# A change to a kernel

A Trainium2 kernel in raw Bass. Each change is traced through the code before it is run; then its result is given, and at the end why.

## The inputs

From the reference program:

~~~python
D_MODEL = 1024
BATCH = 1
SEQ = 256
DEPTH = 2
A_HEADS = 4
A_DK = 128
A_DV = 128
A_KD = A_HEADS * A_DK
A_WIDTH = A_HEADS * A_DV
A_CHUNK = 64
B_Q_HEADS = 8
B_KV_HEADS = 2
B_HEAD_DIM = 64
B_WIDTH = B_Q_HEADS * B_HEAD_DIM
B_KV_WIDTH = B_KV_HEADS * B_HEAD_DIM
WINDOW = 128
ROPE_DIM = B_HEAD_DIM // 4
ROPE_THETA = 500000.0
AB_IN_WIDTH = 2 * A_KD + 2 * A_WIDTH + B_WIDTH + 2 * B_KV_WIDTH
AB_OUT_WIDTH = A_WIDTH + B_WIDTH
POOL_WINDOWS = (2, 4, 8, 16)
POOL_GROUPS = 4
POOL_GROUP = D_MODEL // POOL_GROUPS
D_FF = 2816
CONV_WIDTH = 3
N_EVEN = (DEPTH + 1) // 2
N_ODD = DEPTH // 2
ALPHA = (2.0 * DEPTH) ** 0.25
BETA = (8.0 * DEPTH) ** -0.25
LN_EPS = 1e-5
RMS_EPS = 1e-6
F32 = jnp.float32
GRID_W = 64
CTX_LEN = 256
H_M = 4
DH_M = 128
M_W = H_M * DH_M
H_A = 8
H_KV = 2
DH_A = 64
A_Q = H_A * DH_A
A_KV = H_KV * DH_A
GQA_GROUP = H_A // H_KV
WIN_BLOCK = 128
ROPE_THETA_2 = 10000.0
AB_WIDTHS = (M_W, M_W, M_W, M_W, 4 * H_M, A_Q, A_KV, A_KV)
MIX_W = M_W + A_Q
H_C = 4
def setup_inputs(seed=0):
    out = dict(first_inputs(seed))
    for name, value in second_inputs(seed + 1).items():
        if name != "x":
            out[name + "_2"] = value
    return out
def setup_inputs(seed=0):
    import zlib
    import numpy as np
    out = dict(_drawn_inputs(seed))
    spreads = {}
    factors = {'ada_b': 2.78,
     'hgrn_norm_g': 8.0,
     'attn_sinks': 8.0,
     'pool_scale': 8.0,
     'ffn_conv_b': 8.0,
     'b_mod_2': 6.262,
     'ab_norm_w_2': 8.0,
     'ab_sink_2': 8.0,
     'gla_gate_up_2': 3.499,
     'gla_gate_b_2': 2.741,
     'gla_norm_w_2': 8.0,
     'peer_wq_2': 7.605,
     'peer_keys_2': 7.685,
     'peer_u_2': 8.0,
     'peer_v_2': 7.586}
    for name, (base, spread) in spreads.items():
        noise = np.random.default_rng([zlib.crc32(name.encode()), seed]).standard_normal(out[name].shape)
        drawn = base * np.exp(spread * noise) if base else spread * noise
        out[name] = __import__('jax').numpy.asarray(drawn.astype(out[name].dtype))
    for name, factor in factors.items():
        out[name] = (out[name] * factor).astype(out[name].dtype)
    return out
~~~

## The kernel

This version passes the check below. Parts that the changes do not touch are left out, as marked.

~~~python
from contextlib import ExitStack
import numpy as np
import concourse.bass as bass
from concourse import mybir
from concourse.alu_op_type import AluOpType as ALU
ACT = mybir.ActivationFunctionType
AX = mybir.AxisListType
F32 = mybir.dt.float32
I32 = mybir.dt.int32
U32 = mybir.dt.uint32
BF16 = mybir.dt.bfloat16
F32R = mybir.dt.float32r
P = 128
D = 1024
KD = D // P
T = 256
NT = T // P
# ... lines 18 to 21 left out
A_HEADS, A_DIM, GQA = 8, 64, 4
# ... lines 23 to 393 left out
def modulation(nc, name, c, weights, bias, mods, ident):
# ... lines 395 to 397 left out
    with Stage(nc, name) as st:
# ... lines 399 to 407 left out
        with nc.Block() as block:
# ... lines 409 to 419 left out
            def _(pe):
# ... lines 421 to 434 left out
                for m in range(6 * KD):
                    ins = nc.tensor.transpose(cols[:, m, :], rows[:, m // 4, m % 4 * P:(m % 4 + 1) * P], ident[0:n, 0:n])
# ... lines 437 to 473 left out
class Conditioning:
    GROUPS = 6 * D // 512
    RING, ROWS = 2, 2
    def __init__(self, nc, st, name, c, weights, bias, mods, ident, acc, cols):
        self.nc, self.weights, self.bias, self.mods, self.ident, self.n = nc, weights, bias, mods, ident, c.shape[2]
# ... lines 479 to 508 left out
    def turn(self, pe, g):
        pe.wait_ge(self.s_row, g + 1)
        for m in range(4 * g, 4 * g + 4):
            ins = self.nc.tensor.transpose(self.cols[:, m, :], self.rows[:, g % self.ROWS, m % 4 * P:(m % 4 + 1) * P],
                                           self.ident[0:self.n, 0:self.n])
# ... lines 514 to 801 left out
                                     stop=(c % per_head == per_head - 1)).then_inc(s_mean, 1)
            @block.vector
            def _(dve):
                step = Steps(dve, s_step)
                for h in range(heads):
                    dve.wait_ge(s_mean, (h // in_bank + 1) * in_bank * per_head)
                    step.link(nc.vector.tensor_scalar(rstd[:, h, :], acc[:, h, :], 1.0 / per_head, eps, ALU.mult, ALU.add))
                    step.done(nc.vector.reciprocal(rstd[:, h, :], rstd[:, h, :]))
                for c in range(chunks):
                    nc.vector.scalar_tensor_tensor(y[:, c, :], o[:, c, :], weight(c), gate[:, c, :],
                                                   ALU.mult, ALU.mult).then_inc(s_weighted, 1)
                dve.wait_ge(s_root, 1)
                for c in range(chunks):
                    dve.wait_ge(s_weighted, c + 1)
                    nc.vector.tensor_tensor(y[:, c, :], y[:, c, :], rstd[:, c // per_head, :], ALU.mult)
def rope(nc, name, qk, perm_t, cos, sin):
    with Stage(nc, name) as st:
        chunks = qk.shape[1]
        acc = st.ps("acc", [P, chunks + 1, T])
        turned = st.sb("turned", [P, chunks, T])
        s_perm, s_turned, s_cos = st.sem("perm"), st.sem("turned"), st.sem("cos")
        with nc.Block() as block:
            @block.tensor
            def _(pe):
                for c in range(chunks):
                    nc.tensor.matmul(acc[:, c, :], perm_t, qk[:, c, :], start=True, stop=True).then_inc(s_perm, 1)
            @block.vector
            def _(dve):
                dve.wait_ge(s_perm, chunks)
                nc.vector.tensor_tensor(turned[:], acc[:, 0:chunks, :], over(sin, chunks), ALU.mult).then_inc(s_turned, 1)
                nc.vector.tensor_tensor(qk, qk, over(cos, chunks), ALU.mult).then_inc(s_cos, 1)
                dve.wait_ge(s_turned, 1)
                dve.wait_ge(s_cos, 1)
                nc.vector.tensor_tensor(qk, qk, turned[:], ALU.add)
def rope_tables(nc, name, positions, inv_freq, cos, sin):
    with Stage(nc, name) as st:
        pos, ang, turns, cosine = st.sb("pos", [P, T]), st.sb("ang", [P, T]), st.sb("turns", [P, T]), st.sb("cosine", [P, T])
        s_step = st.sem("step")
        with nc.Block() as block:
            @block.vector
            def _(dve):
                step = Steps(dve, s_step)
                step.link(nc.vector.tensor_copy(pos[:], positions))
                step.link(nc.vector.tensor_scalar(ang[:], pos[:], inv_freq, None, ALU.mult))
                step.link(nc.vector.tensor_scalar(turns[:], ang[:], float(0.5 / np.pi), ROUND, ALU.mult, ALU.add))
                step.link(nc.vector.tensor_scalar(turns[:], turns[:], ROUND, None, ALU.subtract))
                for part in (EVEN_PI_1, EVEN_PI_2, EVEN_PI_3):
                    step.link(nc.vector.scalar_tensor_tensor(ang[:], turns[:], -float(part), ang[:], ALU.mult, ALU.add))
                step.link(nc.vector.tensor_scalar(cosine[:], ang[:], float(np.pi / 2), None, ALU.add))
                step.link(nc.vector.tensor_scalar(turns[:], cosine[:], float(np.pi), float(-2 * np.pi), ALU.is_gt, ALU.mult))
                step.link(nc.vector.tensor_tensor(cosine[:], cosine[:], turns[:], ALU.add))
                for a in (ang, cosine):
                    step.link(nc.vector.tensor_scalar(a[:], a[:], 3.1415925, -3.1415925, ALU.min, ALU.max))
            @block.scalar
            def _(act):
                act.wait_ge(s_step, 12)
                nc.scalar.activation(sin, ang[:], ACT.Sin)
                nc.scalar.activation(cos, cosine[:], ACT.Sin)
def attention(nc, name, tiles, keys, sinks, o, ident):
    with Stage(nc, name) as st:
        pair = 2
        scores = st.ps("scores", [P, 2, pair, 512])
        turned = st.ps("turned", [P, pair, 4, P])
        values, back = st.ps("values", [P, 512]), st.ps("back", [P, GQA, P])
        p, pt = st.sb("p", [P, 2, pair, 512]), st.sb("pt", [P, 2, pair, 4, P])
        m, minus_m = st.sb("m", [P, 2, pair]), st.sb("minus_m", [P, 2, pair])
        sink, denom = st.sb("sink", [P, 3, pair]), st.sb("denom", [P, 3, pair])
        o_tok = st.sb("o_tok", [P, 2, P])
        wide = st.sb("wide", [P, 2, keys.shape[1]])
        s_zero, s_wide = st.sem("zero"), st.sem("wide")
        (s_scores, s_step, s_arg, s_exp, s_turned, s_pt, s_values, s_div, s_o, s_back, s_out) = (
            st.sem(n) for n in ("scores", "step", "arg", "exp", "turned", "pt", "values", "div", "o", "back", "out"))
        per_tile = A_HEADS // pair
        items = [(i, g, c) for i in range(len(tiles)) for g in range(2) for c in range(0, GQA, pair)]
        EXPS = pair + 1
        steps = range(-1, len(items) + 4)
        live = lambda n: 0 <= n < len(items)
        with nc.Block() as block:
            @block.tensor
            def _(pe):
# ... lines 882 to 889 stand in the diff
                        ins = nc.tensor.matmul(scores[:, n % 2, c, 0:ks], q(first + c), wide[:, g, 0:ks], start=True, stop=True)
                    ins.then_inc(s_scores, 1)
                def turn(n):
                    vs = tiles[items[n][0]][2]
                    pe.wait_ge(s_exp, EXPS * (n + 1))
                    if n >= 1:
                        pe.wait_ge(s_pt, n)
                    for c in range(pair):
                        for j in range(len(vs)):
                            ins = nc.tensor.transpose(turned[:, c, j, :], p[:, n % 2, c, j * P:(j + 1) * P], ident)
                    ins.then_inc(s_turned, 1)
                def value(n):
                    i, g, first = items[n]
                    vs = tiles[i][2]
                    pe.wait_ge(s_pt, n + 1)
                    if n >= 1:
                        pe.wait_ge(s_o, n)
                    for c in range(pair):
                        for j, v in enumerate(vs):
                            ins = nc.tensor.matmul(values[:, c * A_DIM:(c + 1) * A_DIM], pt[:, n % 2, c, j, :], v[:, g, :],
                                                   start=(j == 0), stop=(j == len(vs) - 1))
                    ins.then_inc(s_values, 1)
                def features_first(n):
                    pe.wait_ge(s_o, n + 1)
# ... lines 914 to 923 stand in the diff
                nc.vector.memset(wide[:], 0.0).then_inc(s_zero, 1)
                dve.wait_ge(s_zero, 1)
                for g in range(2):
                    rows = slice(g * A_DIM, (g + 1) * A_DIM)
                    nc.vector.tensor_copy(wide[rows, g, :], keys[rows]).then_inc(s_wide, 1)
                def maximum(n):
                    i, g, first = items[n]
                    q, ks, vs, mask, cols = tiles[i]
                    w, b = len(vs) * P, n % 2
                    sk = sinks[:, g * GQA + first:g * GQA + first + pair]
                    dve.wait_ge(s_scores, n + 1)
                    if mask is not None:
                        if n >= 2:
                            dve.wait_ge(s_turned, n - 1)
                        step.link(nc.vector.scalar_tensor_tensor(p[:, b, :, 0:w], scores[:, b, :, 0:w], A_DIM ** -0.5,
                                                                 over(mask, pair), ALU.mult, ALU.add))
                    src = scores if mask is None else p
                    step.link(nc.vector.tensor_reduce(m[:, b], src[:, b, :, 0:w], AX.X, ALU.max))
                    step.link(nc.vector.scalar_tensor_tensor(m[:, b], m[:, b], A_DIM ** -0.5 if mask is None else 1.0, sk,
                                                             ALU.mult, ALU.max))
                    if n >= 2:
                        dve.wait_ge(s_exp, EXPS * (n - 1))
                    nc.vector.tensor_scalar(minus_m[:, b], m[:, b], -1.0, None, ALU.mult).then_inc(s_arg, 1)
                    nc.vector.tensor_tensor(sink[:, n % 3], sk, m[:, b], ALU.subtract).then_inc(s_arg, 1)
                def divide(n):
                    b = n % 3
                    dve.wait_ge(s_exp, EXPS * (n + 1))
                    nc.vector.tensor_tensor(denom[:, b], denom[:, b], sink[:, b], ALU.add).then_inc(s_div, 1)
                    dve.wait_ge(s_div, 2 * n + 1)
                    nc.vector.reciprocal(denom[:, b], denom[:, b]).then_inc(s_div, 1)
                    dve.wait_ge(s_div, 2 * n + 2)
                    dve.wait_ge(s_values, n + 1)
                    if n >= 2:
                        dve.wait_ge(s_back, n - 1)
                    nc.vector.tensor_tensor(o_tok[:, n % 2].rearrange("p (c e) -> p c e", c=pair),
                                            values[:, 0:pair * A_DIM].rearrange("p (c e) -> p c e", c=pair),
                                            bcast(denom[:, b], A_DIM), ALU.mult).then_inc(s_o, 1)
                for n in steps:
                    for work, item in ((maximum, n), (divide, n - 2)):
                        if live(item):
                            work(item)
            @block.scalar
            def _(act):
                def exponentials(n):
                    mask, w, b = tiles[items[n][0]][3], len(tiles[items[n][0]][2]) * P, n % 2
                    act.wait_ge(s_arg, 2 * n + 2)
                    if n >= 2:
                        act.wait_ge(s_turned, n - 1)
                    if n >= 3:
                        act.wait_ge(s_o, n - 2)
                    src, scale = (scores, A_DIM ** -0.5) if mask is None else (p, 1.0)
                    for c in range(pair):
                        nc.scalar.activation(p[:, b, c, 0:w], src[:, b, c, 0:w], ACT.Exp, bias=minus_m[:, b, c:c + 1],
                                             scale=scale, accum_out=denom[:, n % 3, c:c + 1]).then_inc(s_exp, 1)
                    nc.scalar.activation(sink[:, n % 3], sink[:, n % 3], ACT.Exp).then_inc(s_exp, 1)
                def copy(n):
                    vs = tiles[items[n][0]][2]
                    act.wait_ge(s_turned, n + 1)
                    if n >= 2:
                        act.wait_ge(s_values, n - 1)
                    nc.scalar.activation(pt[:, n % 2, :, 0:len(vs), :], turned[:, :, 0:len(vs), :], ACT.Copy).then_inc(s_pt, 1)
                def store_tile(n):
                    if n % per_tile == per_tile - 1:
                        act.wait_ge(s_back, n + 1)
                        nc.scalar.activation(o[:, :, tiles[items[n][0]][4]], back[:], ACT.Copy).then_inc(s_out, 1)
                for n in steps:
                    for work, item in ((exponentials, n), (copy, n - 1), (store_tile, n - 3)):
                        if live(item):
                            work(item)
def pool_mixer(nc, name, h, w_pool, scale, inv_count_dram, x, gate):
    with Stage(nc, name) as st:
        pad = max(POOL_WINDOWS)
        a, b = st.sb("a", [P, KD, pad + T]), st.sb("b", [P, KD, pad + T])
        w = st.sb("w", [P, KD, 2, P])
        inv_count = st.sb("inv_count", [P, len(POOL_WINDOWS), T])
        gs = st.sb("gs", [P, KD])
        acc = st.ps("acc", [P, KD, T])
        s_counts, s_loaded, s_step, s_summed = st.sem("counts"), st.sem("loaded"), st.sem("step"), st.sem("summed")
        with nc.Block() as block:
            @block.sync
# ... lines 1004 to 1035 left out
def log_sigmoid_rows(nc, name, h, w_gates, gate_b, rows, u_cols, ident):
    with Stage(nc, name) as st:
# ... lines 1038 to 1044 left out
        s_wide, s_summed, s_step, s_act, s_u, s_cols = (st.sem(n) for n in ("wide", "summed", "step", "act", "u", "cols"))
        with nc.Block() as block:
            @block.tensor
            def _(pe):
                pe.wait_ge(s_wide, 2)
# ... lines 1050 to 1054 left out
                for d in range(2):
                    for i in range(4):
                        ins = nc.tensor.transpose(cols[:, d, i, :], u[d][:, i * P:(i + 1) * P], ident[0:H, 0:H])
                ins.then_inc(s_cols, 1)
            @block.vector
            def _(dve):
                step = Steps(dve, s_step)
                nc.vector.memset(w_wide[:], 0.0).then_inc(s_wide, 1)
                dve.wait_ge(s_wide, 1)
                nc.vector.tensor_copy(w_wide[:, :, :, 0:H], w_gates[:].rearrange("p k (n c) -> p k n c", n=4)).then_inc(s_wide, 1)
# ... lines 1065 to 1261 left out
def best16(nc, step, groups):
    for values, rest, out, where in groups:
        step.done(nc.vector.max(out[:, 0:8], values))
    step.wait()
    for values, rest, out, where in groups:
        step.done(nc.vector.max_index(where[:, 0:8], out[:, 0:8], values))
        step.done(nc.vector.match_replace(rest, out[:, 0:8], values, float(-3.4e38)))
    step.wait()
    for values, rest, out, where in groups:
        step.done(nc.vector.max(out[:, 8:16], rest))
    step.wait()
    for values, rest, out, where in groups:
        step.done(nc.vector.max_index(where[:, 8:16], out[:, 8:16], rest))
    step.wait()
def best_keys(nc, name, ahead, pair, keys_dram, top, index):
    with Stage(nc, name) as st:
# ... lines 1278 to 1284 left out
        acc, scores = st.ps("acc", [P, 4, 512]), st.ps("scores", [P, 2, 512])
        s_keys, s_hi, s_lo, s_used, s_taken, s_scores, s_copied, s_step, s_best = (
            st.sem(n) for n in ("keys", "hi", "lo", "used", "taken", "scores", "copied", "step", "best"))
        SLOTS, BANKS = 4, 2
        with nc.Block() as block:
# ... lines 1290 to 1294 left out
            def _(pe):
# ... lines 1296 to 1303 left out
                def score(m, slot):
                    pe.wait_ge(s_taken, m + 1 + SLOTS)
                    pe.wait_ge(s_copied, m + 1)
                    for tile in range(tiles):
                        ins = nc.tensor.matmul(scores[:, slot % 2, tile * N_KEYS:(tile + 1) * N_KEYS], q[:, slot, tile * P:(tile + 1) * P],
# ... lines 1309 to 1318 left out
            def _(act):
# ... lines 1320 to 1329 left out
                def copy(m, slot):
                    act.wait_ge(s_scores, m + 1 + SLOTS)
                    act.wait_ge(s_best, m + 1)
                    nc.scalar.activation(s[:, slot].rearrange("p i k -> p (i k)"), scores[:, slot % 2, 0:t],
# ... lines 1334 to 1362 left out
def token_rows(nc, name, h, rows, ident):
    with Stage(nc, name) as st:
# ... lines 1365 to 1367 left out
        with nc.Block() as block:
            @block.tensor
            def _(pe):
                for i in range(tiles):
                    if i >= 2:
                        pe.wait_ge(s_taken, i - 1)
                    for k in range(KD):
                        ins = nc.tensor.transpose(acc[:, i % 2, k, :], h[:, k, i * P:(i + 1) * P], ident)
# ... lines 1376 to 1381 left out
def fetched_experts(nc, name, rows, top, where, uv_rows, x, gate, iota, ident, upcoming=None):
    with Stage(nc, name) as st:
# ... lines 1384 to 1402 left out
        if upcoming:
            beside = Conditioning(nc, st, "next", *upcoming, ident, turned.rearrange("p (b k) c -> p b (k c)", b=2),
# ... lines 1405 to 1408 left out
        with nc.Block() as block:
# ... lines 1410 to 1424 left out
            def _(dve):
# ... lines 1426 to 1486 left out
                def scores(b, side):
# ... lines 1488 to 1505 left out
                for b in range(batches):
                    if b % per_tile == 0:
                        side = select(b // per_tile + 1) if b // per_tile + 1 < tiles else iter(())
                    scores(b, side)
# ... lines 1510 to 1516 left out
            def _(act):
# ... lines 1518 to 1524 left out
                def spread(b):
                    i = b // per_tile
                    act.wait_ge(s_weighted, b + 1)
                    for e in range(b % per_tile * batch, (b % per_tile + 1) * batch):
# ... lines 1529 to 1531 left out
                        nc.scalar.activation(diag[:, n % dring, :], ident, ACT.Copy, scale=gelu[:, i, e:e + 1]).then_inc(s_diag, 1)
# ... lines 1533 to 1559 left out
            def _(pe):
                def turn(i):
# ... lines 1562 to 1566 left out
                    for k in range(KD):
                        ins = nc.tensor.transpose(turned[:, k, :], out[:, k * P:(k + 1) * P], ident)
# ... lines 1569 to 1594 left out
def peer(nc, name, x, norm, mods, cols, w_q, keys_dram, uv_rows, iota, ident, upcoming=None):
    with Stage(nc, name) as st:
# ... lines 1597 to 1600 left out
        with Stage(nc, name + "_pick") as sel:
            pair = sel.sb("hi", [P, KD, t], F32R), sel.sb("lo", [P, KD, t], F32R)
            ahead = Ahead(nc, sel, "wq", w_q)
            with Stage(nc, name + "_in") as tmp:
                h = tmp.sb("h", [P, KD, t])
                layer_norm(nc, name + "_norm", x, h, *norm, Next(h, pair, mods, 3 * KD, cols, ahead))
                token_rows(nc, name + "_rows", h, rows, ident)
            best_keys(nc, name + "_keys", ahead, pair, keys_dram, top, where)
        fetched_experts(nc, name + "_fetch", rows, top, where, uv_rows, x, mods[:, 5 * KD:, cols[0]:], iota, ident, upcoming)
# ... lines 1610 to 1613 left out
CONSTANTS = [("ones", P), ("mean_of_p", P), ("mean_of_d", P), ("ident", P), ("iota", P)]
# ... lines 1615 to 1621 left out
def first_block(nc, d, x, vec, con):
    with Stage(nc, "first") as blk:
# ... lines 1624 to 1631 left out
        modulation(nc, "mod0", c, d["ada_w"][0], ada_b(0), mods, con("ident"))
# ... lines 1633 to 1640 left out
        modulation(nc, "mod1", c, d["ada_w"][1], ada_b(1), mods, con("ident"))
# ... lines 1642 to 1676 left out
def even_mixer(nc, d, ahead, h, x, mods, vec, con):
    with Stage(nc, "mixer") as mix:
# ... lines 1679 to 1697 left out
        with Stage(nc, "swa") as st:
# ... lines 1699 to 1701 left out
            values = [v[:, i, 4 * P:5 * P].rearrange("p (g e) -> p g e", g=2) for i in range(NT)]
            attention(nc, "swa_attention",
                      [(lambda c: qk[:, c, 0:P], P, values[0:1], mask[:, P:2 * P], slice(0, P)),
                       (lambda c: qk[:, c, P:2 * P], 2 * P, values, mask[:], slice(P, 2 * P))],
                      qk[:, GQA, :], vec("sinks"), cat[:, H:, :], con("ident"))
# ... lines 1707 to 1710 left out
def second_block(nc, d, x, out, vec, con):
    with Stage(nc, "second") as blk:
# ... lines 1713 to 1719 left out
        before = vec("ln_g")[:, 3 * KD:4 * KD], vec("ln_b")[:, 3 * KD:4 * KD]
        def peer_layer(layer, x, cols, upcoming=None):
            peer(nc, f"peer{layer}", x, (*ln(layer, 0), con("mean_of_d")), mods[layer], cols, d["peer_wq"][layer],
                 d["peer_keys"][layer], d[f"peer_uv{layer}"], con("iota"), con("ident"), upcoming)
        modulation(nc, "mod20", c, d["w_mod"][0], bias(0), mods[0], con("ident"))
# ... lines 1725 to 1751 left out
def mixer_ab(nc, d, ahead, h, pair, x, mods, vec, con):
    lat = slice(T, 2 * T)
    with Stage(nc, "mixab") as mix:
# ... lines 1755 to 1758 left out
        with Stage(nc, "mlstm") as st:
# ... lines 1760 to 1769 left out
            log_sigmoid_rows(nc, "gate_rows", h, w_gates, gate_b, rows, u_cols, con("ident"))
# ... lines 1771 to 1773 left out
        with Stage(nc, "window") as st:
            rope(nc, "rope2", qk[:, :, lat], perm[:], tables[:, 0, :], tables[:, 1, :])
            values = [v[:, i, 4 * P:5 * P].rearrange("p (g e) -> p g e", g=2) for i in range(2 * NT)]
            tiles = [(lambda c, a=i * P: qk[:, c, a:a + P], 2 * T if i >= NT else T,
                      values if i >= NT else values[0:NT], mask[:, i - NT, :] if i >= NT else None, slice(i * P, (i + 1) * P))
                     for i in range(2 * NT)]
            attention(nc, "window_attention", tiles, qk[:, GQA, :], vec("sinks_2"), cat[:, H:, :], con("ident"))
# ... lines 1781 to 1784 left out
def mixer_c(nc, d, ahead, h, pair, x, mods, vec, con):
    lat = slice(T, 2 * T)
    with Stage(nc, "mixc") as mix:
        gate = mix.sb("gate", [P, KD, T])
        o = mix.sb("o", [P, KD, T])
        with Stage(nc, "gla") as st:
# ... lines 1791 to 1823 left out
            with Stage(nc, "scores") as sc:
# ... lines 1825 to 1959 left out
~~~

## The check

Each version is built for the chip and then run in the instruction-level simulator with its race detector on. The run must end, and the outputs must be finite and agree with the reference within bounds. A version can fail by a data race, a semaphore race, a deadlock, NaN or inf, wrong values, a read of memory that it has not written, or a refusal by the build. The simulator fills memory that was never written with NaN and refuses most reads of bytes that still belong to an earlier tile.

## Change 1, to the kernel above

~~~diff
--- before.py
+++ after.py
@@ -882,8 +882,6 @@
                 def score(n):
                     i, g, first = items[n]
                     q, ks, vs, mask, cols = tiles[i]
-                    if n == 0:
-                        pe.wait_ge(s_wide, 2)
                     if n >= 2:
                         pe.wait_ge(s_exp, EXPS * (n - 1))
                     for c in range(pair):
@@ -914,10 +912,12 @@
                     if n % per_tile == 0 and n:
                         pe.wait_ge(s_out, n // per_tile)
                     nc.tensor.transpose(back[:, n % per_tile, :], o_tok[:, n % 2, :], ident).then_inc(s_back, 1)
+                pe.wait_ge(s_wide, 2)
                 for n in steps:
                     for work, item in ((score, n + 1), (turn, n), (value, n - 1), (features_first, n - 2)):
                         if live(item):
                             work(item)
+                    nc.tensor.matmul(values[:, P:P + T], ident, wide[:, 0, 0:T], start=True, stop=True)
             @block.vector
             def _(dve):
                 step = Steps(dve, s_step)
~~~

### Trace

1. Hunk 1 removes from `score` the lines `if n == 0:` and `pe.wait_ge(s_wide, 2)`. Hunk 2 adds `pe.wait_ge(s_wide, 2)` before the tensor queue's loop over `steps`, and adds at the end of every trip `nc.tensor.matmul(values[:, P:P + T], ident, wide[:, 0, 0:T], start=True, stop=True)`. It touches the PSUM tensor `values` (one bank, 512 fp32), columns 128 to 383, and the SBUF tensors `ident` and `wide`; it carries no semaphore increment.

2. The moved wait. `steps` is `range(-1, len(items) + 4)`, and its first trip, n = -1, runs `score(0)` as the first work; turn(-1), value(-2) and features_first(-3) are not live. The old wait stood at the head of `score(0)`, so it was already the first instruction of the queue. `s_wide` receives two increments, from the two `tensor_copy` calls, which follow `dve.wait_ge(s_zero, 1)`. Nothing changes in order, and each later read of `wide` follows on the same queue. This hunk closes.

3. Operand check. `ident` is [128,128], `wide` is [P, 2, keys.shape[1]]. In `even_mixer` keys are `qk[:, GQA, :]` of width T = 256; in `mixer_ab` the width is 512 (keys reach 2T). `wide[:, 0, 0:256]` is in bounds in both. The output has 256 columns, 128..383 of 512, inside one bank of 2 KiB. The memset writes all of `wide` before `s_zero`, so bytes are written. Legal on size.

4. Who else uses the bank of `values`? `value(n)` writes columns 0..127 by `values[:, c * A_DIM:(c + 1) * A_DIM]`, and `divide(n)` on the vector engine reads `values[:, 0:pair * A_DIM]`, columns 0..127. The bytes differ from the added matmul's, but the bank and all four quadrants are the same. The Trainium skill's PSUM page states that a TensorE write and a VectorE read in one bank and quadrant at once collide even at disjoint columns, and that guarding must be by bank and quadrant.

5. Is the added matmul ordered against that read? The passing code guards value writes with `pe.wait_ge(s_o, n)` in `value(n)`, since `divide(n-1)` increments `s_o` after its read. Trip n of the tensor queue runs score(n+1), turn(n), value(n-1), features_first(n-2), then the added matmul.
Trip -1: score(0), added matmul. No reader of values has run or can run, as `divide(0)` waits `s_values >= 1`.
Trip 0: score(1), turn(0), added matmul; still none.
Trip 1: score(2), turn(1), value(0) with `s_values` to 1, features_first(-1) not live, added matmul. `divide(0)` waits `s_values >= 1`, and then reads `values`. The added matmul is issued directly after value(0), with no wait between. So from `s_values` = 1 the vector engine may read the bank while PE writes columns 128..383.

6. Does another wait put them apart? `divide(0)` also waits `s_exp >= 3` and its own `s_div`; none depends on the added matmul, which increments nothing. The next PE wait after it, in trip 2, is `s_exp` or `s_turned`-related, and lies behind the matmul. In the other direction the matmul has no wait on `s_o`. Trip 2: score(3), turn(2), value(1) waits `s_o >= 1`, features_first(0) waits `s_o >= 1`, then the matmul beside `divide(1)`'s read: `s_o >= 2` is not required. So each trip with a live value leaves the pair unordered.

7. Could the bits matter? The added matmul has start=True, and clears the bank's written bits. Groups of `value` each start with start at j = 0 and end at j = len(vs) - 1; the added matmul lies between whole `value` calls on the in-order queue, so no open group is broken, and columns 0..127 keep their data. Values are unharmed on that count.

8. Later trips. For items 8 in the first block, n runs to 11. In trip 8, value(7) precedes the matmul, next to `divide(7)`; in trips 9 to 11 features_first(7) waits `s_o >= 8` in trip 9, so those matmuls are ordered after all reads. At Stage exit the last matmuls have no increment; whether the Block end drains the engine is not needed for the finding.

9. Weighing. Deadlock: the moved wait is met by the vector queue, which needs nothing from PE first. Numbers: the added columns are read by nobody. What remains is the PSUM bank shared by the matmul write and the VectorE read in `divide`, unordered from trip 1 on whatever the schedule, which a race detector treating bank conflicts should report. Whether it also counts disjoint columns rests on that bank rule.

Verdict before the run: it fails with a data race (chance of passing: 12 in 100).

### Result

The version failed with a data race.

~~~text
PsumBankConflict: PSUM bank conflict (core 0): DVE READ(swa_attention_values) and the earlier PE WRITE(swa_attention_values) both use PSUM bank 6, partitions 0-31, and nothing orders them: the earlier instruction is PE instruction #716 and engine DVE is only synchronized with PE instructions through #715.
Prior Instruction I-1494 :  PE Matmult out=[dt.float32@swa_attention_values_set+128:[[512, 128], [1, 256]]] in=[dt.float32@swa_attention_wide_set:[[512, 128], [1, 256]], dt.float32@all_constants_set+384:[[640, 128], [1, 128]]] start_tensor_calc=True stop_tensor_calc=True tile_size=(128, 128) tile_position=(0, 0) 
Current Instruction I-1646 : DVE TensorTensor wait:S[swa_attention_values]>=1 out=[dt.float32@swa_attention_o_tok_set:[[256, 128], [1, 128]]] in=[dt.float32@swa_attention_values_set:[[512, 128], [1, 128]], dt.float32@swa_attention_denom_set:[[6, 128], [1, 2], [0, 64]]] op=AluOpType.mult  update:S[swa_attention_o]++1
  Fi
~~~

## Trying a fix

Step 5 found it: the message's PE #716 is trip 1's added matmul, #715 the last of `value(0)`, and the DVE reader, waiting for values>=1, is `divide(0)`. `features_first` before `value` places the matmul behind an existing `s_o` wait; all eight PSUM banks are taken.

~~~diff
--- before.py
+++ after.py
@@ -915,8 +915,10 @@
                 pe.wait_ge(s_wide, 2)
                 for n in steps:
-                    for work, item in ((score, n + 1), (turn, n), (value, n - 1), (features_first, n - 2)):
+                    for work, item in ((score, n + 1), (turn, n), (features_first, n - 2)):
                         if live(item):
                             work(item)
                     nc.tensor.matmul(values[:, P:P + T], ident, wide[:, 0, 0:T], start=True, stop=True)
+                    if live(n - 1):
+                        value(n - 1)
             @block.vector
             def _(dve):
~~~

In trip n, `features_first(n - 2)` waits for `s_o` at n - 1, so `divide(n - 2)` has read the bank; `value(n - 1)` then follows the added matmul and its increment covers it. The `s_out` wait now precedes `value(n - 1)`, but `store_tile(n - 3)` and the work before it need only `value(n - 3)` or earlier. The last matmul signals nobody, so it rests on the Block's end, which likely orders it; a pass is expected. Chance of passing: 90 in 100.

The patched version passed the check.

The run confirms that the race is gone and that both callers of `attention` pass, in the simulator only, not on a chip. The patch cures the fault and keeps the matmul in each trip, though no longer at its end. From the second tile on, where item `n - 2` is a tile's first, `value(n - 1)` now stands behind the `s_out` wait. The forecast's word on the Block's end guesses at code that is not printed.

## Why change 1 failed

The deciding rule is that of the Trainium skill's PSUM page: guard by bank and quadrant, not by bytes. Before the change `pe.wait_ge(s_o, n)` stood before each later `value`, the bank's one writer; the new writer came after that call with no wait for the `divide` of the same item. The page measured a TensorE write against a VectorE read at disjoint columns: an error, and mostly wrong data for the reader, on trn2 when the two overlap in time.

The trace in hindsight. The forecast before the first run was right, and steps 4 and 5 decided it. One detail in step 6 is false: "`s_exp` or `s_turned`-related". The tensor queue only increments `s_turned`; its next wait is in `score(3)`, `s_exp` at 3 * 2 = 6. The recounts in step 8 hold: 8 items, trips -1 to 11, with the last unordered matmul in trip 8. The result settles the doubt left in step 9: the checker does count disjoint columns. Step 3's key width of 512 in `mixer_ab` rests on left-out lines; the 256 in `even_mixer` agrees with the row of 512 for `swa_attention_wide_set`. Step 8 left the Block's end open, which the fault does not need; the patched version, too, ends on a matmul without an increment, and passed.

To carry over. When a matmul is added to spare columns of a PSUM tensor, check that its write is ordered against every other engine's access to that bank and quadrant, even where the columns are disjoint and the result is unread.
